# A change to a kernel

A Trainium2 kernel in raw Bass for eight cores. Each change is traced through the code before it is run; then its result is given, and at the end why.

## The inputs

From the reference program:

~~~python
D_MODEL = 1024
BATCH = 8
SEQ = 2048
DEPTH = 1
DEC_BATCH = 128
DEC_SEQ = 4
PAST_LEN = 16384
PAGE_SIZE = 128
N_META = 16
MIX_WIDTH = D_MODEL
POOL_WIDTH = MIX_WIDTH // 2
POOL_WINDOWS = (2, 4, 8, 16)
POOL_GROUPS = len(POOL_WINDOWS)
POOL_GC = POOL_WIDTH // POOL_GROUPS
POOL_CTX = max(POOL_WINDOWS) - 1
MLSTM_WIDTH = MIX_WIDTH - POOL_WIDTH
N_HEADS = 4
HEAD_DIM = MLSTM_WIDTH // N_HEADS
CHUNK = 64
D_FF = 4 * D_MODEL
EPS = 1e-6
IN_COLS = POOL_WIDTH + 4 * MLSTM_WIDTH + 2 * N_HEADS
kernel_name = "hymba_pool_mlstm_decoder_step"
def setup_inputs(seed: int = 0) -> dict:
    key = jax.random.key(seed)
    ks = jax.random.split(key, 20)
    f32 = jnp.float32
    nrm = lambda k, s, sc: jax.random.normal(k, s, f32) * sc
    b_forget = jnp.linspace(3.0, 6.0, N_HEADS)[None, :] + nrm(ks[9], (DEPTH, N_HEADS), 0.1)
    b_input = nrm(ks[10], (DEPTH, N_HEADS), 0.1)
    return {
        'x_prompt': nrm(ks[0], (BATCH, SEQ, D_MODEL), 1.0),
        'x_sample': nrm(ks[1], (DEC_BATCH, DEC_SEQ, D_MODEL), 1.0),
        'state_pool': nrm(ks[2], (DEPTH, DEC_BATCH, POOL_CTX, POOL_WIDTH), 1.0),
        'state_C': nrm(ks[3], (DEPTH, DEC_BATCH, N_HEADS, HEAD_DIM, HEAD_DIM), 0.3),
        'state_n': nrm(ks[4], (DEPTH, DEC_BATCH, N_HEADS, HEAD_DIM), 0.3),
        'state_m': nrm(ks[5], (DEPTH, DEC_BATCH, N_HEADS), 0.5),
        'meta_tokens': nrm(ks[6], (N_META, D_MODEL), 1.0),
        'norm1': 1.0 + nrm(ks[7], (DEPTH, D_MODEL), 0.05),
        'w_in': nrm(ks[8], (DEPTH, D_MODEL, IN_COLS), D_MODEL ** -0.5),
        'b_gate': jnp.concatenate([b_input, b_forget], axis=-1),
        'w_pool': nrm(ks[11], (DEPTH, POOL_GROUPS, POOL_GC, POOL_GC), POOL_GC ** -0.5),
        'pool_scale': 1.0 + nrm(ks[12], (DEPTH, POOL_WIDTH), 0.1),
        'head_gain': 1.0 + nrm(ks[13], (DEPTH, N_HEADS, HEAD_DIM), 0.05),
        'w_out': nrm(ks[14], (DEPTH, MIX_WIDTH, D_MODEL), MIX_WIDTH ** -0.5),
        'norm2': 1.0 + nrm(ks[15], (DEPTH, D_MODEL), 0.05),
        'w_up': nrm(ks[16], (DEPTH, D_MODEL, D_FF), D_MODEL ** -0.5),
        'w_down': nrm(ks[17], (DEPTH, D_FF, D_MODEL), D_FF ** -0.5),
        'norm_f': 1.0 + nrm(ks[18], (D_MODEL,), 0.05),
    }
~~~

## The kernel

This version passes the check below. Parts that the changes do not touch are left out, as marked.

~~~python
import numpy as np
import concourse.bass as bass
import concourse.mybir as mybir
from contextlib import ExitStack
from concourse.bass_utils import run_bass_kernel_spmd
F32 = mybir.dt.float32
BF16 = mybir.dt.bfloat16
ALU = mybir.AluOpType
AF = mybir.ActivationFunctionType
NCORES = 8
D = 1024
SEQ = 2048
NT = 16
# ... lines 14 to 17 left out
QSC = float(128 ** -0.5)
# ... lines 19 to 25 stand in the diff
S_SLOT = 13
for _t in range(NT):
    _n = _t + 2
# ... lines 29 to 35 stand in the diff
        M_SEQ += [('nv', SAMP), ('nt', SAMP)]
# ... lines 37 to 40 left out
NM = {k: n for n, k in enumerate(M_SEQ)}
N0 = {k: n for n, k in enumerate(T0_SEQ)}
N1 = {k: n for n, k in enumerate(T1_SEQ)}
# ... lines 44 to 50 left out
SD = {w: n + 1 for n, w in enumerate(['wsm0', 'wsm1', 'wsm2', 'wsm3', 'kwm', 'kws', 'qss', 'n1a', 'pr0', 'pr1', 'pr2', 'pr3',
                                      'dn', 'zs0', 'zs1', 'zs2', 'zs3', 'd1', 'd2', 'd3', 'r2', 's1', 's3',
# ... lines 53 to 59 stand in the diff
FILL = {}
for _t in range(NT):
# ... lines 62 to 71 left out
for _t in range(NT):
# ... lines 73 to 76 left out
UP_SAMP = 112
UP_P7 = 116
U_ALL = 132
def pair_block(m):
    return (m // 16, m % 16) if m < UP_SAMP else (7, m - UP_P7)
# ... lines 82 to 96 stand in the diff
    nc = bass.Bass("TRN2", target_bir_lowering=False, dynamic_dma_scratch_size=4096)
    te, se, ve, ge, sy = nc.tensor, nc.scalar, nc.vector, nc.gpsimd, nc.sync
    def din(name, shape):
        return nc.dram_tensor(name, list(shape), F32, kind="ExternalInput").ap()
    def dout(name, shape):
        return nc.dram_tensor(name, list(shape), F32, kind="ExternalOutput").ap()
    xp = din("xp", [SEQ, D]); xs = din("xs", [64, D]); meta = din("meta", [16, D])
    spool = din("spool", [128, 4 * 16 * 19])
# ... lines 105 to 109 left out
    yp = dout("yp", [SEQ, D]); ys = dout("ys", [64, D])
    pool_p = dout("pool_p", [128, 4, 15]); C_p = dout("C_p", [128, 4, 129]); m_p = dout("m_p", [4, 1])
    pool_s = dout("pool_s", [128, 4 * 16 * 19]); C_s = dout("C_s", [128, 64, 128])
    n_s = dout("n_s", [128, 64]); m_s = dout("m_s", [4, 16])
    x2d = nc.dram_tensor("x2d", [17 * 128, D], F32, kind="Internal").ap()
# ... lines 115 to 121 stand in the diff
        off = {}
        def sb(name, shape, dt=F32, at=None):
            n = 1
            for s in shape[1:]:
                n *= s
            size = n * (4 if dt == F32 else 2)
            o = base[0] if at is None else at
            t = nc.alloc_sbuf_tensor_at(name, list(shape), dt, offset=o, align_bytes=2 if dt == BF16 else 4)
            if at is None:
                base[0] = o + ((size + 31) // 32) * 32
            assert o + size <= top, (name, o + size)
            off[name] = o
            return t
# ... lines 135 to 138 left out
        def S(name):
            if name not in sems:
                sems[name] = es.enter_context(nc.semaphore("s_" + name))
            return sems[name]
# ... lines 143 to 149 left out
        hgB = sb("hgB", [128, 512]); gcols = sb("gcols", [128, 21])
# ... lines 151 to 154 left out
        xt = [sb("xt%d" % i, [128, D]) for i in range(4)]
        stat = sb("stat", [128, 12]); st1, st2, stf = stat[:, 0:2], stat[:, 2:4], [stat[:, 4 + 4 * i:8 + 4 * i] for i in range(2)]
        xn2T = [sb("xn2T%d" % i, [128, 8, 256], BF16) for i in range(2)]
        rr = [sb("rr%d" % i, [128, 512]) for i in range(2)]
        ast = [sb("ast%d" % i, [128, 2, 4, 128], BF16) for i in range(2)]
        vtS = sb("vtS", [80, 4, 130], BF16); ktm = sb("ktm", [80, 4, 128], BF16); wsm = sb("wsm", [80, 17, 4])
        decS = sb("decS", [128, 4, 16]); qss = sb("qss", [128, 4, 64], BF16); PtS = sb("PtS", [64, 4, 64], BF16)
        numC = sb("numC", [128, 4, 64]); Zs = sb("Zs", [128, 4, 64], BF16); ogs = sb("ogs", [64, 512])
        colS = sb("colS", [80, 12]); colSw = sb("colSw", [64, 20]); C0b = sb("C0b", [128, 8, 128], BF16)
# ... lines 164 to 167 left out
        kT = [sb("kT%d" % i, [128, 4, 128], BF16) for i in range(2)]
        vt = [sb("vt%d" % i, [128, 4, 130], BF16) for i in range(2)]
        og = [sb("og%d" % i, [128, 512]) for i in range(2)]
        utile = [sb("utile%d" % i, [128, 4, 143]) for i in range(2)]
        Wa = sb("Wa", [128, 4, 143]); Wb = sb("Wb", [128, 3, 143])
        zt = [sb("zt%d" % i, [128, 4, 128], BF16) for i in range(2)]
        Dt = sb("Dt", [128, 4, 128]); RB = sb("RB", [128, 4, 128])
        gx = [sb("gx%d" % i, [36, 2, 128]) for i in range(2)]; rowsP = sb("rowsP", [4, 5, 128])
# ... lines 176 to 178 left out
        FM = [sb("FM%d" % i, [4, 2, 128]) for i in range(2)]
        colL = [sb("colL%d" % i, [128, 12]) for i in range(3)]; colW = [sb("colW%d" % i, [128, 16]) for i in range(2)]
        dec = [sb("dec%d" % i, [128, 4]) for i in range(2)]
# ... lines 182 to 186 left out
        Us = sb("Us", [128, 64, 19], at=e6); Usa = sb("Usa", [128, 64, 19], at=e6 + 4864); Usb = sb("Usb", [128, 48, 19], at=e6 + 9728)
# ... lines 188 to 191 left out
        Dts = sb("Dts", [64, 4, 64], at=e5); RBs = sb("RBs", [128, 4, 64], at=e5 + 1024); kwm = sb("kwm", [80, 4, 128], BF16, at=e5 + 2048)
        xnTs = sb("xnTs", [128, 8, 80], BF16, at=e5 + 3072); qTs = sb("qTs", [128, 4, 64], BF16, at=e5 + 4352)
        kTs = sb("kTs", [128, 4, 80], BF16, at=e5 + 4864)
        rowsS = sb("rowsS", [4, 5, 128], at=off["xn2T1"]); den8 = sb("den8", [64, 8], at=e5 + 7104)
        pb = ((mix_base + 63) // 64) * 64
# ... lines 197 to 202 stand in the diff
        kz = [sb("kz%d" % i, [64, 4, 128], BF16, at=off['wup2'] + 2048 + 1024 * i) for i in range(2)]
        AA_, EMN_, WS_, MR_, LF_ = range(5)
# ... lines 205 to 207 left out
        def m_bank(w, t):
            return PM[NM[(w, t)] % 2]
        def h4(ap):
# ... lines 211 to 220 stand in the diff
            return 80 if t == SAMP else 128
        def pe_program():
            def free_a(w, t):
                n = NA[(w, t)]
                if n >= 2:
                    te.wait_ge(S('a%d_drained' % (n % 2)), n // 2)
            def filled_a(ins, w, t):
                ins.then_inc(S('a%d_filled' % (NA[(w, t)] % 2)), 1)
            def free_m(w, t):
                n = NM[(w, t)]
                if n >= 2:
                    te.wait_ge(S('m%d_drained' % (n % 2)), n // 2)
            def filled_m(ins, w, t):
                ins.then_inc(S('m%d_filled' % (NM[(w, t)] % 2)), 1)
# ... lines 235 to 248 left out
            def fm(w, t):
                n, X, b = width(t), x_of(t), a_bank(w, t)
                if w == 'q' and t == SAMP:
                    n = 64
                free_a(w, t)
                te.wait_ge(S('w_in_' + w), 16)
                for c in range(4):
                    for k in range(8):
                        ins = te.matmul(b[:, c * 128:c * 128 + n], lhsT=INPROJ[w][:, k, c * 128:(c + 1) * 128], rhs=X[:, k, 0:n],
                                        start=k == 0, stop=k == 7)
                filled_a(ins, w, t)
# ... lines 260 to 289 left out
            def fill(t, place):
                for m in range(M_FIRST[(t, place)], M_FIRST[(t, place)] + FILL[t][place]):
                    up(m)
# ... lines 293 to 319 left out
            def state(t):
                if t == SAMP:
# ... lines 322 to 324 left out
                    te.wait_ge(S('pset'), PSET['vtS'])
                else:
                    te.wait_ge(S('t1_drained'), N1[('kT', t)] + 1)
                K_, V_ = (kwm, vtS) if t == SAMP else (kw, vt[t % 2])
                for w, h0 in (('c01', 0), ('c23', 2)):
                    free_m(w, t)
# ... lines 331 to 336 stand in the diff
                free_a('pool', t)
# ... lines 338 to 388 left out
            te.wait_ge(S('a%d_drained' % (NA[('k', SAMP)] % 2)), NA[('k', SAMP)] // 2 + 1)
            for h in range(4):
                ins = te.transpose(out=T1[0:80, h * 128:(h + 1) * 128], in_=kTs[:, h, :], identity=ident_bf[:])
            ins.then_inc(S('t1_filled'), 1)
# ... lines 393 to 402 stand in the diff
# ... lines 403 to 427 left out
            for t in range(NT):
# ... lines 429 to 434 left out
# ... lines 435 to 450 stand in the diff
# ... lines 451 to 488 left out
            for n in range(17):
                t = DOWN[n]
                rows_ = 64 if t == SAMP else 128
                av = a_view(n)
                for half in range(2):
                    d = 2 * n + half
# ... lines 495 to 504 stand in the diff
                if 2 <= n < 10:
                    sample_state(n - 2)
        def a_view(n):
            if DOWN[n] == SAMP:
                return aTl[n % 3][:].rearrange("p f c -> p (f c)")[:, 0:2048].rearrange("p (f c) -> p f c", c=64)
            return aTl[n % 3][:]
        def act_program():
            def A(out, in_, func, **kw):
                return se.activation(out=out, in_=in_, func=func, **kw)
            def own(ins):
                own.n += 1
                return ins.then_inc(S('act'), 1)
            own.n = 0
            def after_own(ins):
                ins._wait_ge(S('act'), own.n)
                return ins
# ... lines 521 to 525 left out
            def m_filled(w, t):
                n = NM[(w, t)]
                se.wait_ge(S('m%d_filled' % (n % 2)), n // 2 + 1)
            def m_drained(ins, w, t):
                ins.then_inc(S('m%d_drained' % (NM[(w, t)] % 2)), 1)
# ... lines 531 to 545 left out
            def softplus(t):
                n = width(t)
                g_ = gx_of(t)
                se.wait_ge(S('gate'), NG[('TT', t)])
                own(A(g_[32:36, 1, 0:n], g_[32:36, 1, 0:n], AF.Exp, scale=-1.0))
                after_own(A(g_[32:36, 1, 0:n], g_[32:36, 1, 0:n], AF.Ln, bias=1.0)).then_inc(S('softplus'), 1)
# ... lines 552 to 558 stand in the diff
                se.wait_ge(S('u_filled'), m + 1)
                if m >= 2:
                    se.wait_ge(S('sq_done'), m - 1)
                A(rr[m % 2][:], PU[m % 2][:], AF.Relu).then_inc(S('rr_full'), 1)
            def fill(t, place):
                for m in range(M_FIRST[(t, place)], M_FIRST[(t, place)] + FILL[t][place]):
                    relu(m)
# ... lines 566 to 591 left out
            def o_gate(t):
                n = 64 if t == SAMP else 128
                o_ = ogs if t == SAMP else og[t % 2]
                c = NA[('o', t)]
                se.wait_ge(S('a%d_drained' % (c % 2)), c // 2 + 1)
                own(A(o_[0:n, :], o_[0:n, :], AF.Ln, bias=1.0))
# ... lines 598 to 616 stand in the diff
                if t == S_SLOT + 1:
                    se.wait_ge(S('samp'), SD['mh3'])
                for w, h0 in (('n01', 0), ('n23', 2)):
                    m_filled(w, t)
                    m_drained(A(numS[:, h0:h0 + 2, :], m_bank(w, t)[:, 0:258].rearrange("p (h t) -> p h t", h=2), AF.Copy), w, t)
# ... lines 622 to 660 left out
            A(decr[:, :], rowsS[:, MR_, 0:64].rearrange("h (j t) -> h j t", t=4)[:, :, 3], AF.Exp, scale=-1.0).then_inc(S('decr'), 1)
            gate_exps(SAMP)
            v_evict(1)
# ... lines 664 to 680 stand in the diff
            se.wait_ge(S('spool_in'), 16)
# ... lines 682 to 685 left out
# ... lines 686 to 692 stand in the diff
# ... lines 693 to 696 left out
            for t in range(NT):
# ... lines 698 to 705 left out
                if n < NT:
                    u_evict(n)
# ... lines 708 to 720 stand in the diff
# ... lines 721 to 739 left out
# ... lines 740 to 746 stand in the diff
# ... lines 747 to 750 left out
                after_own(A(s_[0:rows_, 1:2], s_[0:rows_, 1:2], AF.Exp, scale=-0.5)).then_inc(S('frstd'), 1)
        def dve_program():
# ... lines 753 to 786 left out
            def m_filled(w, t):
                n = NM[(w, t)]
                ve.wait_ge(S('m%d_filled' % (n % 2)), n // 2 + 1)
            def m_drained(ins, w, t):
                ins.then_inc(S('m%d_drained' % (NM[(w, t)] % 2)), 1)
            def m_drained_wait(w, t):
                n = NM[(w, t)]
                ve.wait_ge(S('m%d_drained' % (n % 2)), n // 2 + 1)
# ... lines 795 to 823 left out
            def gate_samp():
# ... lines 825 to 850 left out
                gate(after_gate(tt(rows[:, WS_, 0:n], rows[:, AA_, 0:n], rows[:, LF_, 0:n], ALU.subtract)), 'WSA', SAMP)
# ... lines 852 to 868 stand in the diff
                gate(after_gate(ts(rows[:, AA_, :], rows[:, AA_, :], Mc, ALU.subtract)), 'AAr', t)
# ... lines 870 to 882 left out
            def pt(t):
                m_filled('qk', t)
                ve.wait_ge(S('dt_ready'), t + 1)
                if t >= 1:
                    m_filled('n23', t - 1)
# ... lines 888 to 904 stand in the diff
                    o_ = a[:, 0, :, :].rearrange("p f c -> p (f c)")
                    rr_ = rr[m % 2][:]
                tt(o_, rr_, rr_, ALU.mult).then_inc(S('sq_done'), 1)
            def fill(t, place):
                for m in range(M_FIRST[(t, place)], M_FIRST[(t, place)] + FILL[t][place]):
                    square(m)
# ... lines 911 to 979 left out
# ... lines 980 to 986 stand in the diff
            ve.wait_ge(S('t1_filled'), N1[('kT', SAMP)] + 1)
# ... lines 988 to 993 stand in the diff
                m_drained(ve.tensor_copy(out=Cf[:, h0:h0 + 2, :], in_=m_bank(w, SAMP)[:, 0:258].rearrange("p (h t) -> p h t", h=2)), w, SAMP)
            m_filled('qk', SAMP)
            ve.wait_ge(S('dts_ready'), 2)
            m_drained(tt(PtS[:], h4(m_bank('qk', SAMP)[:])[0:64, :, 0:64], Dts[:], ALU.mult), 'qk', SAMP)
            c = NA[('q', SAMP)]
# ... lines 999 to 1005 stand in the diff
# ... lines 1006 to 1009 left out
            m_drained(after_samp(tt(n1s[:], n1s[:], m_bank('n1', SAMP)[:, 0:64].rearrange("p (h j) -> p h j", h=4), ALU.add)), 'n1', SAMP)
            m_filled('den', SAMP)
            m_drained(ve.tensor_copy(out=den8[:], in_=m_bank('den', SAMP)[0:64, 0:8]), 'den', SAMP)
# ... lines 1013 to 1021 left out
            for t in range(NT):
# ... lines 1023 to 1032 left out
                if n < NT:
# ... lines 1034 to 1039 stand in the diff
                mix_heads(t)
# ... lines 1041 to 1084 left out
            def sample_state(e):
                C_ = C0f[e % 3]
                ve.wait_ge(S('c0f%d' % (e % 3)), 16 * (e // 3 + 1))
                for jj in range(2):
                    j = 2 * e + jj
                    ve.wait_ge(S('cs_filled'), j + 1)
                    for h in range(4):
                        ins = stt(C_[:, jj * 4 + h, :], C_[:, jj * 4 + h, :], decS[:, h, j:j + 1], PS[j % 2][:, h * 128:(h + 1) * 128],
# ... lines 1093 to 1102 stand in the diff
                    ve.wait_ge(S('d_filled'), d + 1)
                    tt(xh, xh, PS[2 + d % 4][0:rows_, :], ALU.add).then_inc(S('d_drained'), 1)
# ... lines 1105 to 1110 left out
        def pool_program():
# ... lines 1112 to 1127 left out
            def window_sums(t):
# ... lines 1129 to 1140 left out
                tt(Wb[:, 2, 15:143], Wa[:, 3, 15:143], Wa[:, 3, 7:135], ALU.add)._wait_ge(S('sums'), 3 * t + 3).then_inc(S('win_sums'), 1)
            def context(t):
                n = NA[('u', t - 1)]
                ge.wait_ge(S('a%d_drained' % (n % 2)), n // 2 + 1)
                if t >= 2:
# ... lines 1146 to 1152 stand in the diff
                n = NA[('q', t)]
                ge.wait_ge(S('a%d_drained' % (n % 2)), n // 2 + 1)
# ... lines 1155 to 1184 left out
            pset(ge.memset(vt[0][:, :, 128:130], 1.0), 'vt0')
# ... lines 1186 to 1192 stand in the diff
            weights(w_out_sb[:, 4:8, :].rearrange("p k c -> p (k c)"), w_out_d[1], 'w_out1')
# ... lines 1194 to 1208 left out
            for t in range(NT):
# ... lines 1210 to 1224 left out
                if t == 1:
                    ge.wait_ge(S('samp'), SD['zs3'])
                    n = NA[('o', SAMP)]
                    ge.wait_ge(S('a%d_filled' % (n % 2)), n // 2 + 1)
# ... lines 1229 to 1236 stand in the diff
                if t == 0:
# ... lines 1238 to 1255 left out
            for j in range(16):
                if j >= 2:
                    ge.wait_ge(S('cs_filled'), j - 1)
                tt(kz[j % 2][:], ktm[0:64, :, :], wsm[0:64, j, :].unsqueeze(2).to_broadcast([64, 4, 128]), ALU.mult).then_inc(S('kz_ready'), 1)
        def sp_program():
            def dma(out, in_, sem):
                sy.dma_start(out=out, in_=in_, allow_slow_non_contiguous=True).then_inc(S(sem), 16)
            def x_load(i):
# ... lines 1264 to 1275 stand in the diff
                sy.wait_ge(S('a%d_drained' % (c % 2)), c // 2 + 1)
                dma(x2d[r0:r0 + n, :], xt[i % 4][0:n, :], 'x2o%d' % (i % 4))
            def x2_free(i):
                sy.wait_ge(S('x2o%d' % (i % 4)), 16 * (i // 4 + 1))
                sy.wait_ge(S('xn_ready'), N0[('x2', SAMP if i == 16 else i)] + 1)
# ... lines 1281 to 1361 stand in the diff
            n = NG[('MPR', NT - 1)]
            sy.wait_ge(S('gate'), n)
            dma(m_p, mpr, 'm_p')
# ... lines 1365 to 1371 stand in the diff
                    sy.wait_ge(S('d_filled'), 2 * (n - 2))
                if t == SAMP:
                    sy.wait_ge(S('ast0_out'), 16 * 30)
# ... lines 1375 to 1398 stand in the diff
                dma(C0f[e][:], sC[:, 8 * e:8 * e + 8, :], 'c0f%d' % e)
            for n in range(17):
                if n + 3 < 17:
# ... lines 1402 to 1417 stand in the diff
                    dma(C_s[:, 8 * e:8 * e + 8, :], C0f[e % 3][:], 'cs_out%d' % (e % 3))
# ... lines 1419 to 1421 left out
            sy.wait_ge(S('m_p'), 16)
# ... lines 1423 to 1495 left out
~~~

## The check

Each version is built for the chip and then run in the instruction-level simulator with its race detector on. The run must end, and the outputs must be finite and agree with the reference within bounds. A version can fail by a data race, a semaphore race, a deadlock, NaN or inf, wrong values, a read of memory that it has not written, or a refusal by the build. The simulator fills memory that was never written with NaN and refuses most reads of bytes that still belong to an earlier tile.

## Change 1, to the kernel above

~~~diff
--- before.py
+++ after.py
@@ -19,7 +19,9 @@
 SAMP = 'S'
 A_SEQ = [('g', SAMP), ('k', SAMP), ('g', 0), ('k', 0), ('g', 1), ('k', 1), ('v', SAMP), ('v', 0), ('v', 1),
          ('q', SAMP), ('q', 0), ('q', 1), ('u', SAMP), ('u', 0), ('u', 1), ('o', SAMP), ('o', 0), ('o', 1)]
-M_SEQ = [('c01', SAMP), ('c23', SAMP), ('qk', SAMP), ('n1', SAMP), ('den', SAMP)]
+M_SEQ = [('cl', SAMP), ('rb', SAMP), ('ds', SAMP), ('cl', 0), ('rb', 0), ('c01', SAMP), ('c23', SAMP), ('qk', SAMP), ('n1', SAMP),
+         ('den', SAMP)]
+EARLY = 4
 T0_SEQ = [('xn', SAMP), ('xn', 0), ('xn', 1), ('xn', 2)]
 T1_SEQ = [('kT', SAMP)]
 C0_SLOTS = range(3, 11)
@@ -29,7 +31,8 @@
     A_SEQ += [(_w, _n) for _w in 'guqkv' if _n < NT]
     A_SEQ += [('c0', _t - 3)] if _t in C0_SLOTS else []
     A_SEQ += [('pool', _t)] + ([('o', _n)] if _n < NT else []) + [('out0', _t), ('out1', _t)]
-    M_SEQ += [(_w, _t) for _w in ('qk', 'n01', 'n23', 'c01', 'c23')]
+    M_SEQ += [(_w, _t) for _w in ('qk', 'n01', 'n23')] + ([('cl', _t + 1), ('rb', _t + 1)] if _t + 1 < EARLY else [])
+    M_SEQ += [(_w, _t) for _w in ('c01', 'c23')]
     T0_SEQ += ([('xn', _t + 3)] if _t + 3 < NT else []) + [('x2', _t)]
     T1_SEQ += [('kT', _t), ('mh', _t)]
     if _t == S_SLOT:
@@ -53,7 +56,7 @@
                                       'mh0', 'mh1', 'mh2', 'mh3'])}
 PSET = {w: n + 1 for n, w in enumerate(['id0', 'ident_bf', 'wg0', 'wga', 'wgb', 'idf0', 'ident_f', 'zeros4', 'mc0', 'mc1', 'mc2',
                                         'maskb', 'ones_bf', 'ones_f', 'vtS', 'vt0', 'vt'])}
-DOWN = list(range(8)) + [SAMP] + list(range(8, 16))
+DOWN = [14, 15] + list(range(8)) + [SAMP] + list(range(8, 14))
 def ev(t):
     return 1 if t == SAMP else t + 2
 PLACES = ('g', 'u', 'k', 'mh', 'out', 'tr', 'x2')
@@ -82,15 +85,14 @@
 def stored_with(m):
     if m < UP_SAMP:
         return m // 2, m % 2
-    if m < UP_P7:
-        return 56 + m - UP_SAMP, 0
-    return 60 + (m - UP_P7) // 2, (m - UP_P7) % 2
+    return 56 + m - UP_SAMP, 0
 def groups_for(i):
     if i < 56:
         return 2 * i + 2
-    if i < 60:
-        return UP_SAMP + i - 55
-    return UP_P7 + 2 * (i - 60) + 2
+    return UP_SAMP + i - 55
+def x_loads(n):
+    b = (n + 2) % 4
+    return (6 if b == 0 else 5) + (n - (2, 3, 4, 5)[b]) // 4
 def ssq_of(t):
     return 15 if t == SAMP else t + 1 + (t > S_SLOT)
 def build_nc():
@@ -115,7 +117,6 @@
     aTd = nc.dram_tensor("aTd", [16, 128, 32, 128], BF16, kind="Internal").ap()
     aTs = nc.dram_tensor("aTs", [128, 32, 64], BF16, kind="Internal").ap()
     rowsd = nc.dram_tensor("rowsd", [17, 4, 4, 128], F32, kind="Internal").ap()
-    decd = nc.dram_tensor("decd", [4, 16], F32, kind="Internal").ap()
     with ExitStack() as es:
         base = [((nc.sbuf_base + 63) // 64) * 64]
         top = 229344
@@ -197,6 +198,7 @@
         wdn = [sb("wdn%d" % u, [128, 4, D], BF16, at=(off['wk'], off['wv'], off['wq'], off['wu'], off['wo'], pb, off['w_out_sb'],
                                                         off['w_out_sb'] + 8192)[u]) for u in range(8)]
         aTl = [sb("aTl%d" % i, [128, 32, 128], BF16, at=pb + 8192 * (i + 1)) for i in range(3)]
+        aT7 = sb("aT7", [128, 2, 32, 128], BF16, at=pb + 8192)
         assert pb + 4 * 8192 <= mix_free
         C0f = [sb("C0f%d" % i, [128, 8, 128], at=off['wup0'] + 4096 * i) for i in range(3)]
         gfB = sb("gfB", [128, D], at=off['wup0'] + 3 * 4096); junk = sb("junk", [128, D], BF16, at=off['wup2'])
@@ -211,10 +213,10 @@
             return ap.rearrange("p (h t) -> p h t", h=4)
         def x_of(t):
             return xnTs if t == SAMP else xnT[t % 2]
+        def rows_in(t):
+            return rowsS if t == SAMP or (t < EARLY and t % 2) else rowsP
         def gx_of(t):
             return gxS if t == SAMP else gx[t % 2]
-        def rows_of(t):
-            return rowsS if t == SAMP else rowsP
         def before(t):
             return S_SLOT if t == SAMP else SAMP if t == S_SLOT + 1 else t - 1
         def width(t):
@@ -331,6 +333,20 @@
                     for h in (h0, h0 + 1):
                         ins = te.matmul(m_bank(w, t)[:, (h - h0) * 129:(h - h0 + 1) * 129], lhsT=K_[:, h, :], rhs=V_[:, h, 0:129])
                     filled_m(ins, w, t)
+            def row_columns(t):
+                n, rows = width(t), rows_in(t)
+                free_m('cl', t)
+                te.wait_ge(S('gate_exps'), ev(t))
+                te.wait_ge(S('pset'), PSET['ident_f'])
+                for q, r in enumerate((AA_, EMN_, WS_)):
+                    ins = te.transpose(out=m_bank('cl', t)[0:n, 4 * q:4 * q + 4], in_=rows[:, r, 0:n], identity=ident_f[0:4, 0:4])
+                filled_m(ins, 'cl', t)
+            def row_spread(t):
+                n, rows = (64 if t == SAMP else 128), rows_in(t)
+                free_m('rb', t)
+                for h in range(4):
+                    ins = te.matmul(m_bank('rb', t)[:, h * 128:h * 128 + n], lhsT=ident_f[0:4, h:h + 1].to_broadcast([4, 128]), rhs=rows[:, MR_, 0:n])
+                filled_m(ins, 'rb', t)
             def pool_mm(t):
                 n = 64 if t == SAMP else 128
                 Z = Zs if t == SAMP else zt[t % 2]
@@ -393,10 +409,19 @@
             tm('v', SAMP)
             tm('v', 0)
             tm('v', 1)
+            row_columns(SAMP)
+            row_spread(SAMP)
+            free_m('ds', SAMP)
+            te.wait_ge(S('decr'), 1)
+            for h in range(4):
+                ins = te.matmul(m_bank('ds', SAMP)[:, h * 16:h * 16 + 16], lhsT=ident_f[0:4, h:h + 1].to_broadcast([4, 128]), rhs=decr[:, :])
+            filled_m(ins, 'ds', SAMP)
             fm('q', SAMP)
+            fm('q', 0)
+            row_columns(0)
+            row_spread(0)
+            fm('q', 1)
             state(SAMP)
-            fm('q', 0)
-            fm('q', 1)
             n = NA[('q', SAMP)]
             te.wait_ge(S('a%d_drained' % (n % 2)), n // 2 + 1)
             free_m('qk', SAMP)
@@ -435,16 +460,21 @@
                 if n < NT:
                     fm('u', n)
                 fill(t, 'u')
+                if t + 1 < EARLY:
+                    row_columns(t + 1)
+                    row_spread(t + 1)
+                    fm('q', n)
                 state(t)
                 if t == S_SLOT + 1:
                     xn_tr('x2', SAMP, 64)
                 if n < NT:
-                    fm('q', n)
+                    if t + 1 >= EARLY:
+                        fm('q', n)
                     fm('k', n)
                     tm('v', n)
-                fill(t, 'k')
                 if t in C0_SLOTS:
                     sample_c0(t - 3)
+                fill(t, 'k')
                 pool_mm(t)
                 mixh_tr(t)
                 if n < NT:
@@ -495,10 +525,13 @@
                     b = PS[2 + d % 4]
                     if d >= 4:
                         te.wait_ge(S('d_drained'), d - 3)
-                    te.wait_ge(S('aT%d' % (n % 3)), 16 * (n // 3 + 1))
+                    if n >= 2:
+                        te.wait_ge(S('aT%d' % (n % 3)), 16 * (n // 3 + (n % 3 == 2)))
                     for f in range(32):
                         if n == 0 and half == 0 and f % 4 == 0:
                             te.wait_ge(S('w_dn%d' % (f // 4)), 16)
+                        if n == 0 and half == 0 and f % 2 == 0:
+                            te.wait_ge(S('sq_done'), UP_P7 + f // 2 + 1)
                         ins = te.matmul(b[0:rows_, :], lhsT=av[:, f, 0:rows_], rhs=wdn[f // 4][:, f % 4, half * 512:(half + 1) * 512],
                                         start=f == 0, stop=f == 31)
                     ins.then_inc(S('d_filled'), 1)
@@ -552,7 +585,7 @@
             def gate_exps(t):
                 n = width(t)
                 se.wait_ge(S('gate'), NG[('ms', t)] if t == SAMP else NG[('MNEG', t)])
-                rows = rows_of(t)
+                rows = rows_in(t)
                 A(rows[:, EMN_, 0:n], rows[:, LF_, 0:n], AF.Exp)
                 A(rows[:, WS_, 0:n], rows[:, WS_, 0:n], AF.Exp).then_inc(S('gate_exps'), 1)
             def relu(m):
@@ -598,19 +631,34 @@
                 after_own(A(o_[0:n, :], o_[0:n, :], AF.Exp, scale=-1.0)).then_inc(S('og_raw'), 1)
             def decays(t):
                 c = colL[t % 3]
-                se.wait_ge(S('rb'), 16 * (t + 1))
-                se.wait_ge(S('cl%d' % (t % 3)), 16 * (t // 3 + 1))
+                if t < EARLY:
+                    m_filled('rb', t)
+                    n = NM[('cl', t)]
+                    se.wait_ge(S('m%d_drained' % (n % 2)), n // 2 + 1)
+                else:
+                    se.wait_ge(S('rb'), 16 * (t - EARLY + 1))
+                    se.wait_ge(S('cl%d' % (t % 3)), 16 * ((t - EARLY) // 3 + 1))
                 if t >= 1:
                     n = NM[('qk', t - 1)]
                     se.wait_ge(S('m%d_drained' % (n % 2)), n // 2 + 1)
-                for h in range(4):
-                    ins = A(Dt[:, h, :], RB[:, h, :], AF.Exp, scale=-1.0, bias=c[:, h:h + 1])
-                ins.then_inc(S('dt_exp'), 1)
                 if t >= 2:
                     n = NM[('c23', t - 2)]
                     se.wait_ge(S('m%d_drained' % (n % 2)), n // 2 + 1)
-                own(A(RB[:], RB[:], AF.Exp, scale=-1.0)._wait_ge(S('dt_exp'), t + 1))
-                after_own(A(dec[t % 2][:], RB[:, :, 127], AF.Copy)).then_inc(S('inter'), 1)
+                if t < EARLY:
+                    if t >= 1:
+                        se.wait_ge(S('qs_ready'), t)
+                    own(A(RB[:], h4(m_bank('rb', t)[:]), AF.Exp, scale=-1.0))
+                    seen = own.n
+                    for h in range(4):
+                        ins = A(Dt[:, h, :], m_bank('rb', t)[:, h * 128:(h + 1) * 128], AF.Exp, scale=-1.0, bias=c[:, h:h + 1])
+                    m_drained(ins, 'rb', t)
+                    A(dec[t % 2][:], RB[:, :, 127], AF.Copy)._wait_ge(S('act'), seen).then_inc(S('inter'), 1)
+                else:
+                    for h in range(4):
+                        ins = A(Dt[:, h, :], RB[:, h, :], AF.Exp, scale=-1.0, bias=c[:, h:h + 1])
+                    ins.then_inc(S('dt_exp'), 1)
+                    own(A(RB[:], RB[:], AF.Exp, scale=-1.0)._wait_ge(S('dt_exp'), t - EARLY + 1))
+                    after_own(A(dec[t % 2][:], RB[:, :, 127], AF.Copy)).then_inc(S('inter'), 1)
             def num_evict(t):
                 if t >= 1:
                     se.wait_ge(S('mixh_ready'), t)
@@ -664,17 +712,20 @@
             a_filled('q', SAMP)
             a_drained(A(qTs[:], h4(a_bank('q', SAMP)[:])[:, :, 0:64], AF.Copy, scale=QSC), 'q', SAMP)
             gate_exps(0)
+            m_filled('rb', SAMP)
+            n = NM[('cl', SAMP)]
+            se.wait_ge(S('m%d_drained' % (n % 2)), n // 2 + 1)
+            bS = h4(m_bank('rb', SAMP)[:])
+            A(RBs[:], bS[:, :, 0:64], AF.Exp, scale=-1.0).then_inc(S('inters'), 1)
+            for h in range(4):
+                ins = A(Dts[:, h, :], bS[0:64, h, 0:64], AF.Exp, scale=-1.0, bias=colS[0:64, h:h + 1])
+            m_drained(ins, 'rb', SAMP)
             q_evict(0)
+            decays(0)
             q_evict(1)
-            gate_exps(1)
             se.wait_ge(S('samp'), SD['kws'])
             A(ktm[:], h4(T1[0:80, 0:512]), AF.Copy).then_inc(S('t1_drained'), 1)
-            se.wait_ge(S('colS'), 16)
-            se.wait_ge(S('rbs'), 16)
-            for h in range(4):
-                ins = A(Dts[:, h, :], RBs[0:64, h, :], AF.Exp, scale=-1.0, bias=colS[0:64, h:h + 1])
-            ins.then_inc(S('dts_exp'), 1)
-            A(RBs[:], RBs[:], AF.Exp, scale=-1.0)._wait_ge(S('dts_exp'), 1).then_inc(S('inters'), 1)
+            gate_exps(1)
             cb(0)
             a_filled('u', SAMP)
             uS = h4(a_bank('u', SAMP)[:])
@@ -686,7 +737,6 @@
             a_drained(A(utile[0][:, :, 0:15], uS[:, :, 65:80], AF.Copy), 'u', SAMP)
             u_evict(0)
             u_evict(1)
-            decays(0)
             o_exp(SAMP)
             o_exp(0)
             o_exp(1)
@@ -708,13 +758,16 @@
                     gate_exps(n)
                 head_rstd(t, 128, colW[t % 2])
                 fill(t, 'u')
+                if t + 1 < EARLY:
+                    decays(t + 1)
                 if n < NT:
                     q_evict(n)
                 if t < NT - 1:
                     cb(t + 1)
-                    decays(t + 1)
                 if n < NT:
                     v_evict(n)
+                if EARLY <= t + 1 < NT:
+                    decays(t + 1)
                 fill(t, 'k')
                 mixt(t)
                 if n < NT:
@@ -740,7 +793,7 @@
             for m in range(M_SEAM, U_ALL):
                 relu(m)
             for n in range(17):
-                i = 17 + n
+                i = n + 2
                 rows_ = 64 if DOWN[n] == SAMP else 128
                 s_ = stf[n % 2]
                 se.wait_ge(S('d_drained'), 2 * n + 2)
@@ -852,17 +905,23 @@
                 gate(after_gate(stt(rows[:, LF_, 0:n], fm[:, 0, 0:n], -1.0, fm[:, 1, 0:n], ALU.mult, ALU.subtract)), 'MNEG', SAMP)
                 gate(after_gate(ts(msr[:, :], r3(rows[:, LF_, 0:64])[:, :, 3], -1.0, ALU.mult)), 'ms', SAMP)
             def gate_rows(t):
-                rows, g_, fm, pf = rowsP, gx[t % 2], FM[t % 2], FM[1 - t % 2]
+                rows, g_, fm, pf = rows_in(t), gx[t % 2], FM[t % 2], FM[1 - t % 2]
                 c = 79 if t == 0 else 127
                 Fc, Mc = pf[:, 0, c:c + 1], pf[:, 1, c:c + 1]
                 ve.wait_ge(S('softplus'), ev(t))
                 if t >= 1:
                     ve.wait_ge(S('gate_exps'), ev(t) - 1)
+                if 1 <= t <= EARLY:
+                    m_filled('rb', SAMP if t == 1 else t - 2)
+                if t == 1:
+                    ve.wait_ge(S('decr'), 1)
+                if t == EARLY + 1:
+                    m_filled('rb', EARLY - 2)
                 gate(stt(rows[:, LF_, :], g_[32:36, 0, :], 0.0, g_[32:36, 1, :], ALU.min, ALU.subtract), 'LF', t)
                 gate(after_gate(ve.tensor_tensor_scan(out=fm[:, 0, :], data0=rows[:, LF_, :], data1=zeros4, initial=Fc,
                                                       op0=ALU.add, op1=ALU.add)), 'FF', t)
-                if t >= 1:
-                    ve.wait_ge(S('rows_out'), 16 * (ev(t) - 1))
+                if t > EARLY:
+                    ve.wait_ge(S('rows_out'), 16 * (t - EARLY))
                 gate(after_gate(tt(rows[:, AA_, :], g_[0:4, 0, :], fm[:, 0, :], ALU.subtract)), 'AA', t)
                 gate(after_gate(ve.tensor_tensor_scan(out=fm[:, 1, :], data0=rows[:, AA_, :], data1=rows[:, AA_, :], initial=Mc,
                                                       op0=ALU.max, op1=ALU.max)), 'MM', t)
@@ -888,17 +947,31 @@
                 m_drained(tt(Pt[:], h4(m_bank('qk', t)[:]), Dt[:], ALU.mult), 'qk', t)
             def kw_(t):
                 ve.wait_ge(S('t1_filled'), N1[('kT', t)] + 1)
-                ve.wait_ge(S('cl%d' % (t % 3)), 16 * (t // 3 + 1))
+                if t < EARLY:
+                    m_drained_wait('cl', t)
+                else:
+                    ve.wait_ge(S('cl%d' % (t % 3)), 16 * ((t - EARLY) // 3 + 1))
                 if t >= 1:
                     m_filled('c23', t - 1)
                 tt(kw[:], h4(T1[:, 0:512]), colL[t % 3][:, 8:12].unsqueeze(2).to_broadcast([128, 4, 128]), ALU.mult).then_inc(S('t1_drained'), 1)
+            def columns(t):
+                m_filled('cl', t)
+                if t >= 3:
+                    ve.wait_ge(S('inter'), t - 2)
+                m_drained(ve.tensor_copy(out=colL[t % 3][:], in_=m_bank('cl', t)[:, 0:12]), 'cl', t)
             def square(m):
                 ve.wait_ge(S('rr_full'), m + 1)
                 i, half = stored_with(m)
                 a = ast[i % 2]
-                if half == 0 and i >= 2:
+                if m == UP_P7:
+                    ve.wait_ge(S('pool_p'), 16)
+                if half == 0 and i >= 2 and m < UP_P7:
                     ve.wait_ge(S('ast%d_out' % (i % 2)), 16 * (i // 2))
-                if m < UP_SAMP or m >= UP_P7:
+                if m >= UP_P7:
+                    c = m - UP_P7
+                    o_ = aT7[:, :, 2 * c:2 * c + 2, :].rearrange("p t f c -> p f t c")
+                    rr_ = rr[m % 2][:].rearrange("p (f t c) -> p f t c", f=2, t=2)
+                elif m < UP_SAMP:
                     o_ = a[:].rearrange("p t f c -> p f t c")[:, 2 * half:2 * half + 2, :, :]
                     rr_ = rr[m % 2][:].rearrange("p (f t c) -> p f t c", f=2, t=2)
                 else:
@@ -980,7 +1053,9 @@
             k_evict(1)
             gate_samp()
             gate_rows(0)
-            ve.wait_ge(S('colS'), 16)
+            m_filled('cl', SAMP)
+            m_drained(ve.tensor_copy(out=colS[:], in_=m_bank('cl', SAMP)[0:80, 0:12]), 'cl', SAMP)
+            m_drained_wait('cl', SAMP)
             ve.wait_ge(S('pset'), PSET['mc2'])
             for h in range(4):
                 samp(ts(wsm[:, :, h], maskcols[:, :], colS[:, 8 + h:9 + h], ALU.mult), 'wsm%d' % h)
@@ -988,6 +1063,9 @@
             kS = h4(T1[0:80, 0:512])
             samp(after_samp(tt(kwm[:], kS, wsm[:, 16, :].unsqueeze(2).to_broadcast([80, 4, 128]), ALU.mult)), 'kwm')
             samp(tt(kws[:], kS[0:64], colS[0:64, 8:12].unsqueeze(2).to_broadcast([64, 4, 128]), ALU.mult), 'kws')
+            m_filled('ds', SAMP)
+            m_drained(ve.tensor_copy(out=decS[:], in_=m_bank('ds', SAMP)[:, 0:64].rearrange("p (h j) -> p h j", h=4)), 'ds', SAMP)
+            columns(0)
             gate_rows(1)
             for w, h0 in (('c01', 0), ('c23', 2)):
                 m_filled(w, SAMP)
@@ -999,7 +1077,7 @@
             ve.wait_ge(S('a%d_drained' % (c % 2)), c // 2 + 1)
             ve.wait_ge(S('inters'), 1)
             samp(tt(qss[:], qTs[:], RBs[:], ALU.mult), 'qss')
-            ve.wait_ge(S('decS_in'), 16)
+            m_drained_wait('ds', SAMP)
             n0v = n0f.rearrange("p (j h) -> p h j", h=4)
             samp(tt(n1s[:], n0v, decS[:], ALU.mult), 'n1a')
             ve.wait_ge(S('samp'), SD['qss'])
@@ -1034,6 +1112,8 @@
                     gate_rows(n)
                 head_scale(t)
                 fill(t, 'u')
+                if t + 1 < EARLY:
+                    columns(t + 1)
                 cf(t)
                 if t == S_SLOT + 1:
                     xn2t(SAMP)
@@ -1093,10 +1173,11 @@
                                   ALU.mult, ALU.add)
                     ins.then_inc(S('cs_drained'), 1)
             for n in range(17):
-                i = 17 + n
+                i = n + 2
                 rows_ = 64 if DOWN[n] == SAMP else 128
                 x_ = xt[i % 4][0:rows_, :]
-                ve.wait_ge(S('x%d' % (i % 4)), 16 * (i // 4 + 1))
+                if n >= 2:
+                    ve.wait_ge(S('x%d' % (i % 4)), 16 * x_loads(n))
                 for half in range(2):
                     d = 2 * n + half
                     xh = x_[:, half * 512:(half + 1) * 512]
@@ -1146,7 +1227,11 @@
                     ge.wait_ge(S('zt_ready'), t - 1)
                 ge.tensor_copy(out=utile[t % 2][:, :, 0:15], in_=utile[(t - 1) % 2][:, :, 128:143]).then_inc(S('ctx'), 1)
             def mask(t):
-                ge.wait_ge(S('dt_exp'), t + 1)
+                if t < EARLY:
+                    n = NM[('rb', t)]
+                    ge.wait_ge(S('m%d_drained' % (n % 2)), n // 2 + 1)
+                else:
+                    ge.wait_ge(S('dt_exp'), t - EARLY + 1)
                 keep(Dt[:], [[0, 4], [1, 128]], ALU.is_ge, 0, -1).then_inc(S('dt_ready'), 1)
             def queries(t):
                 ge.wait_ge(S('inter'), t + 1)
@@ -1186,7 +1271,8 @@
             pset(ge.memset(vt[1][:, :, 128:130], 1.0), 'vt')
             weights(w_pool_sb[:].rearrange("p g c -> p (g c)"), w_pool_d, 'w_pool')
             weights(w_out_sb[:, 0:4, :].rearrange("p k c -> p (k c)"), w_out_d[0], 'w_out0')
-            ge.wait_ge(S('dts_exp'), 1)
+            n = NM[('rb', SAMP)]
+            ge.wait_ge(S('m%d_drained' % (n % 2)), n // 2 + 1)
             D4 = Dts[:].rearrange("p h (j t) -> p h j t", t=4)
             keep(D4, [[0, 4], [-4, 16], [0, 4]], ALU.is_ge, 0, 1).then_inc(S('dts_ready'), 1)
             keep(D4, [[0, 4], [4, 16], [1, 4]], ALU.is_ge, 0, -1)._wait_ge(S('dts_ready'), 1).then_inc(S('dts_ready'), 1)
@@ -1229,8 +1315,6 @@
                     ge.wait_ge(S('pool_s'), 16)
                     ge.wait_ge(S('n_s'), 16)
                     ge.wait_ge(S('m_s'), 16)
-                    ge.wait_ge(S('decd_out'), 16)
-                    ge.wait_ge(S('rows_out'), 16)
                     up_block(5)
                     up_block(6)
                     up_block(7)
@@ -1264,12 +1348,12 @@
                 b = xt[i % 4]
                 if i < NT:
                     dma(b[:], xp[128 * i:128 * i + 128, :], 'x%d' % (i % 4))
-                elif i == NT:
+                else:
                     dma(b[0:64, :], xs[:, :], 'x%d' % (i % 4))
-                else:
-                    t = DOWN[i - 17]
-                    r0, n = (2048, 64) if t == SAMP else (128 * t, 128)
-                    dma(b[0:n, :], x2d[r0:r0 + n, :], 'x%d' % (i % 4))
+            def x2_load(n):
+                t = DOWN[n]
+                r0, rows_ = (2048, 64) if t == SAMP else (128 * t, 128)
+                dma(xt[(n + 2) % 4][0:rows_, :], x2d[r0:r0 + rows_, :], 'x%d' % ((n + 2) % 4))
             def x2_store(t):
                 i, r0, n = (16, 2048, 64) if t == SAMP else (t, 128 * t, 128)
                 c = NA[('out1', t)]
@@ -1281,81 +1365,72 @@
             def a_store(i):
                 a = ast[i % 2]
                 sy.wait_ge(S('sq_done'), groups_for(i))
-                if i < 56 or i >= 60:
-                    g, j = (i // 8, i % 8) if i < 56 else (7, i - 60)
+                if i < 56:
+                    g, j = i // 8, i % 8
                     dma(aTd[2 * g:2 * g + 2, :, 4 * j:4 * j + 4, :].rearrange("t p f c -> p t f c"), a[:], 'ast%d_out' % (i % 2))
                 else:
                     j = i - 56
                     dma(aTs[:, 8 * j:8 * j + 8, :], a[:, 0, :, :].rearrange("p f c -> p (f c)").rearrange("p (f c) -> p f c", c=64),
                         'ast%d_out' % (i % 2))
             def rows_out(t):
-                n = width(t)
                 sy.wait_ge(S('gate_exps'), ev(t))
-                dma(rowsd[ev(t) - 1].rearrange("q h t -> h q t")[:, :, 0:n], rows_of(t)[:, 0:4, 0:n], 'rows_out')
+                dma(rowsd[t].rearrange("q h t -> h q t"), rowsP[:, 0:4, :], 'rows_out')
             def cols_in(t):
-                if t == SAMP:
-                    sy.wait_ge(S('rows_out'), 16)
-                    dma(colS[:], rowsd[0, 0:3].rearrange("q h t -> t (q h)")[0:80], 'colS')
-                else:
-                    sy.wait_ge(S('rows_out'), 16 * ev(t))
-                    if t >= 3:
-                        sy.wait_ge(S('tail'), 6 * (t - 3) + 2)
-                        sy.wait_ge(S('t1_drained'), N1[('kT', t - 3)] + 1)
-                        sy.wait_ge(S('dt_exp'), t - 2)
-                    dma(colL[t % 3][:], rowsd[ev(t) - 1, 0:3].rearrange("q h t -> t (q h)"), 'cl%d' % (t % 3))
+                sy.wait_ge(S('rows_out'), 16 * (t - EARLY + 1))
+                sy.wait_ge(S('tail'), 6 * (t - 3) + 2)
+                sy.wait_ge(S('t1_drained'), N1[('kT', t - 3)] + 1)
+                sy.wait_ge(S('inter'), t - 2)
+                dma(colL[t % 3][:], rowsd[t, 0:3].rearrange("q h t -> t (q h)"), 'cl%d' % (t % 3))
             def rb_in(t):
-                sy.wait_ge(S('rows_out'), 16 * ev(t))
-                if t >= 1:
-                    sy.wait_ge(S('qs_ready'), t)
-                    sy.wait_ge(S('inter'), t)
-                dma(RB[:].rearrange("p h t -> p (h t)"), rowsd[ev(t) - 1, 3].rearrange("h t -> (h t)").partition_broadcast(128), 'rb')
+                sy.wait_ge(S('rows_out'), 16 * (t - EARLY + 1))
+                sy.wait_ge(S('qs_ready'), t)
+                sy.wait_ge(S('inter'), t)
+                dma(RB[:].rearrange("p h t -> p (h t)"), rowsd[t, 3].rearrange("h t -> (h t)").partition_broadcast(128), 'rb')
             dma(xt[3][0:64, :], xs[:, :], 'xs_in')
             dma(xt[3][64:80, :], meta[:, :], 'meta_in')
             x_load(0)
             x_load(1)
-            sy.wait_ge(S('decr'), 1)
-            dma(decd, decr[:], 'decd_out')
-            rows_out(SAMP)
-            cols_in(SAMP)
-            dma(RBs[:], rowsd[0, 3].partition_broadcast(128)[:, :, 0:64], 'rbs')
-            sy.wait_ge(S('decd_out'), 16)
-            dma(decS[:].rearrange("p h j -> p (h j)"), decd.rearrange("h j -> (h j)").partition_broadcast(128), 'decS_in')
+            sy.wait_ge(S('w_in_v'), 16)
+            dma(Us[:].rearrange("p a b -> p (a b)"), spool, 'spool_in')
             sy.wait_ge(S('gate'), NG[('ms', SAMP)])
             dma(m_s, msr[:], 'm_s')
-            dma(Us[:].rearrange("p a b -> p (a b)"), spool, 'spool_in')
-            rows_out(0)
-            cols_in(0)
-            rb_in(0)
+            sy.wait_ge(S('w_in_u'), 16)
+            dma(hgB[:], head_gain.partition_broadcast(128), 'hgB_in')
             x_load(2)
-            dma(hgB[:], head_gain.partition_broadcast(128), 'hgB_in')
-            x_load(3)
-            rows_out(1)
-            cols_in(1)
             n = NM[('n1', SAMP)]
             sy.wait_ge(S('m%d_drained' % (n % 2)), n // 2 + 1)
             dma(n_s, n1s[:].rearrange("p h j -> p (h j)"), 'n_s')
+            x_load(3)
             sy.wait_ge(S('us_ready'), 1)
             dma(pool_s, Us[:].rearrange("p a b -> p (a b)"), 'pool_s')
             stored = 0
             for t in range(NT):
-                if t >= 1 and t + 3 <= 18:
+                if t >= 1 and t + 3 <= 16:
                     x2_free(t - 1)
                     x_load(t + 3)
-                if t + 1 < NT:
+                if t == 14:
+                    x2_free(13)
+                    x2_load(3)
+                if EARLY <= t + 1 < NT:
                     rb_in(t + 1)
                 if t == S_SLOT + 1:
                     x2_store(SAMP)
-                if t + 2 < NT:
+                    dma(pool_p, utile[(NT - 1) % 2][:, :, 128:143], 'pool_p')
+                if t == 15:
+                    x2_free(16)
+                    x2_load(2)
+                if EARLY <= t + 2 < NT:
                     rows_out(t + 2)
                 while groups_for(stored) <= M_FIRST[(t, 'u')] + FILL[t]['u']:
                     a_store(stored)
                     stored += 1
-                if t + 2 < NT:
+                if EARLY <= t + 2 < NT:
                     cols_in(t + 2)
                 while groups_for(stored) <= M_FIRST[(t, 'k')] + FILL[t]['k']:
                     a_store(stored)
                     stored += 1
-                x2_store(t)
+                if t < 14:
+                    x2_store(t)
                 while groups_for(stored) <= M_FIRST[(t, 'x2')] + FILL[t]['x2']:
                     a_store(stored)
                     stored += 1
@@ -1365,7 +1440,6 @@
             n = NM[('c23', NT - 1)]
             sy.wait_ge(S('m%d_drained' % (n % 2)), n // 2 + 1)
             dma(C_p, Cf[:], 'C_p')
-            dma(pool_p, utile[(NT - 1) % 2][:, :, 128:143], 'pool_p')
             def a_load(n):
                 t = DOWN[n]
                 if n >= 3:
@@ -1375,24 +1449,18 @@
                     sy.wait_ge(S('ast1_out'), 16 * 30)
                     dma(a_view(n), aTs, 'aT%d' % (n % 3))
                 else:
-                    c = 4 * (t // 2 + 1) if t < 14 else 34
+                    c = 4 * (t // 2 + 1)
                     sy.wait_ge(S('ast0_out'), 16 * c)
                     sy.wait_ge(S('ast1_out'), 16 * c)
                     dma(aTl[n % 3][:], aTd[t], 'aT%d' % (n % 3))
             n = NA[('out1', NT - 1)]
             sy.wait_ge(S('a%d_filled' % (n % 2)), n // 2 + 1)
-            sy.wait_ge(S('rows_out'), 16 * 17)
-            sy.wait_ge(S('pool_p'), 16)
-            a_load(0)
-            a_load(1)
+            sy.wait_ge(S('rows_out'), 16 * (NT - EARLY))
+            sy.wait_ge(S('m_p'), 16)
             a_load(2)
-            x2_free(15)
-            x_load(19)
-            while stored < 68:
+            while stored < 60:
                 a_store(stored)
                 stored += 1
-            x2_free(16)
-            x_load(20)
             sy.wait_ge(S('u_filled'), U_ALL)
             dma(gfB[:], norm_f.partition_broadcast(128), 'gfB_in')
             for e in range(3):
@@ -1402,16 +1470,16 @@
                     a_load(n + 3)
                     if n >= 1:
                         sy.wait_ge(S('y_out%d' % ((n - 1) % 4)), 16 * ((n - 1) // 4 + 1))
-                        x_load(17 + n + 3)
+                        x2_load(n + 3)
                 if 3 <= n < 8:
                     sy.wait_ge(S('cs_out%d' % (n % 3)), 16 * (n // 3))
                     dma(C0f[n % 3][:], sC[:, 8 * n:8 * n + 8, :], 'c0f%d' % (n % 3))
                 t = DOWN[n]
                 sy.wait_ge(S('y_ready'), n + 1)
                 if t == SAMP:
-                    dma(ys, xt[(17 + n) % 4][0:64, :], 'y_out%d' % (n % 4))
-                else:
-                    dma(yp[128 * t:128 * t + 128, :], xt[(17 + n) % 4][:], 'y_out%d' % (n % 4))
+                    dma(ys, xt[(n + 2) % 4][0:64, :], 'y_out%d' % (n % 4))
+                else:
+                    dma(yp[128 * t:128 * t + 128, :], xt[(n + 2) % 4][:], 'y_out%d' % (n % 4))
                 if 2 <= n < 10:
                     e = n - 2
                     sy.wait_ge(S('cs_drained'), 2 * e + 2)
~~~

### Trace

1. Hunks in order.
   - `M_SEQ` gains cl, rb and ds for SAMP and cl/rb for tiles 0 to 3 (`EARLY = 4`) on the two PM banks.
   - `DOWN` starts with 14, 15; `stored_with`, `groups_for` shrink to 60 stores; `x_loads` is new; `decd` goes.
   - `aT7` overlays `pb + 8192`; `rows_in` alternates rowsP/rowsS.
   - PE gains `row_columns`, `row_spread`, a ds matmul; q moves ahead of state; `fill(t, 'k')` moves after c0; the down waits change.
   - ACT: `decays` reads PSUM for t < 4. DVE: `gate_rows` waits, `columns`, `square` into aT7. Pool: `mask` waits, two waits dropped. SP: DMAs dropped and reordered, `x2_load`.

2. PM numbering: clS 0, rbS 1, dsS 2, cl0 3, rb0 4, c01S 5, c23S 6, qkS 7, n1S 8, denS 9, qk0 10, n01 11, n23 12, cl1 13, rb1 14, c01 15, c23 16. PE prologue order is row_columns(S), row_spread(S), ds, q S, q 0, row_columns(0), row_spread(0), q 1, state(S): the same order. In the loop the printed calls come after `fill(t, 'u')` and before `state(t)`, matching cl, rb, c01, c23. A_SEQ has q S, q 0, q 1 and u, q, k, v, which the moved `fm('q', n)` keeps.

3. Does the prologue close a cycle? ds (n=2) needs `m0_drained` 1, from the DVE's colS copy. cl0 (n=3) needs `m1_drained` 1, from ACT's last Dts exponential, which itself waits for clS drained. rb0 (n=4) needs `m0_drained` 2, the DVE's decS copy, behind kwm and kws. Those need T1, filled before `tm('v', SAMP)`, and no later ACT work. ACT's ktm copy waits for 'kws', which the DVE reaches without it. decays(0) waits for rb0 filled and cl0 drained by `columns(0)`, right after decS. c23S (n=6) needs `m0_drained` 3, from decays(0). Every edge points backwards; no cycle.

4. Slot 0: cl1 (13) needs n01 drained, rb1 (14) needs n23 drained, both from num_evict. c01 (15) needs `columns(1)`, c23 (16) needs decays(1). DVE runs `columns(t + 1)` before `cf(t)`; decays(1) needs qk 0 drained, qs_ready 1 and cl1, all earlier. Slot 2 (cl3 27, rb3 28) repeats it. Slot 3 has no cl/rb, and decays(4) runs after `v_evict` from DMA.

5. Do drained counts from two engines mix? A PM bank is refilled only after its previous drain, so the n-th increment is fixed whichever engine makes it.

6. Row buffers: SAMP rowsS, 0 rowsP, 1 rowsS, 2 rowsP, 3 rowsS, 4 on rowsP. gate_rows(1) overwrites SAMP rows after gate_exps 2, rbS filled and decr. gate_rows(2), (3), (4) wait for rb 0, 1, 2 filled; cl reads precede rb in PE order, and matmuls complete in program order according to the Trainium skill's TensorE page. gate_rows(5) waits `rows_out` 16 before AA; LF_ is row 4, outside the DMA's `0:4`, and EMN's read of it is covered by gate_exps.

7. rowsS lies on `xn2T1`. Can xn2T1 be filled while row 3 is live? Its first natural writer is pair 1, from x2 of tile 2; that transpose comes after tile 2's outputs on PE, hence after row_spread(3) in slot 2. gate_exps(3) precedes that too. The line choosing the xn2T buffer is left out; on the pair numbering this closes.

8. Operands: fp32 transposes use `ident_f[0:4, 0:4]` and write 12 fp32 columns; row_spread selects row h with a step-0 stationary, K = 4, M = 128, N up to 128, inside one 2 KiB bank. Default-start matmuls on disjoint columns clear bits and not data (the Trainium skill's PSUM page). The PE waits gate_exps, as the DMA of all four rows used to. ident_f is covered by the pset wait and decr by `S('decr')`.

9. decays, early: RB is overwritten after qs_ready t; Dt after qk t-1 drained; dec after c23 t-2 drained. The dec copy waits on `seen`, the RB exponential. `mask` waits for rb drained, carried by the last Dt exponential. Late: dt_exp at t=4 is 1 on both sides. rb_in(4) needs inter 4 and qs_ready 4. cl semaphores: t=4 cl1 16, t=5 cl2 16, t=6 cl0 16, t=7 cl1 32, all matching.

10. `columns(3)` rewrites colL[0]. decays(0) is covered by inter 1, and kw_(0), an earlier DVE read, by `m_filled('cl', 3)`: PE waited for kw_(0)'s `t1_drained` in state(0), before it filled cl 3. The tail reader's engine is left out; `tail` for tile 0 belongs two slots back.

11. Down inputs. aT7 is 2 x 8192 bytes, exactly aTl[0] and aTl[1], which `a_view(0)` and `a_view(1)` read. Square m=116 writes f 0:2, m=131 writes f 30:32, both tiles. PE waits sq_done 117 at f=0 and 132 at f=30. n=2 waits aT2 16, n=3 aT0 16 (first load), n=5 aT2 32: correct. a_load(3) waits `d_filled` 2, after tile 14 is read.

12. What lies under aT7? From kT on, offsets are vt 2048, og 4160, utile 8256, Wa 12864, zt 16896, Dt 18944, RB 20992, gx 23040, rowsP 25088, plus a left-out start. Squares from 116 need tile 15's x2, so rr_full follows out1(15) on PE, which consumed those buffers. RB's and the columns' DMAs feed decays(15), also ordered. The one store not consumed by PE is pool_p from utile[1]; `ve.wait_ge(S('pool_p'), 16)` covers it. FM and later names lie past 24576 relative, in aTl[2] or beyond, and a_load(2) waits rows_out 192 and m_p. mpr's address is left out.

13. pool_p now goes out at t=14 after x2_store(SAMP). That waits out1 SAMP drained; PE could fill it only with everything two or more back in A_SEQ drained, including u 15 of slot 13. context(15) writes columns 0:15, disjoint from 128:143.

14. xt: tiles 14 and 15 stay in xt[2] and xt[3], as n=0, 1 use. x2_load(3) into xt[1] follows x2_free(13), with x1 count 5. x2_load(2) into xt[0] follows x2_free(16), whose x2o0 needs 80 from stores 0, 4, 8, 12, SAMP; x0 count is 6 with x_load(16). x2_load(4) waits y_out0, x2_load(6) waits y_out2: buffers match. The sources in x2d were stored long before.

15. Stores: 60, 30 per ast buffer; tile 13 needs 28. `while stored < 60` finishes them. pool_s, n_s and m_s still guard up_block(5); the removed decd and rows waits had no remaining DMA. x_load(3) over xs now follows n1 drained, a later point than xn S.

16. PE's `fill(t, 'k')` after c0: c0 needs k drained. If the DVE evicted k after its own 'k' fill this would block, but those lines are left out. No printed line shows that order.

17. Weighing: no printed line yields a fault. The riskiest new access is square(116) over mixer buffers, closed by rr_full behind out1(15) and the pool_p wait. Remaining doubt is hidden addresses and the moved fill. The forecast is a pass.

Verdict before the run: it passes the check (chance of passing: 75 in 100).

### Result

The version read memory that it had not written, or went out of bounds.

~~~text
RuntimeError: Attempt to read data for sbuf tensor aTl0_159 (id: 122) accessed memory that's potentially conflicting with
  - aT7_162 (line 130, 
~~~

## Trying a fix

The refused read goes through `aTl0`, and the bytes belong to `aT7`; id 122 is the reader's. The text is cut after `line 130, `, which by the line count is the allocation call in `sb`. Both names start at `pb + 8192`. The change makes `square(m)` for m >= 116 write tiles 14 and 15 through `aT7` and drops their `a_load` calls, yet `a_view(0)` still returns `aTl[0][:]` and `a_view(1)` returns `aTl[1][:]`. Nothing writes either name before n = 0 and 1. Step 11 found the addresses equal, but the simulator refuses this read of another tensor's bytes. The repair must read through the name that was written. `a_view` serves both tiles, mending the same slip for `aTl1`; from n = 2 on, `a_load` writes the tensor that the matmul reads.

~~~diff
--- before.py
+++ after.py
@@ -539,4 +539,6 @@
                     sample_state(n - 2)
         def a_view(n):
+            if n < 2:
+                return aT7[:, n, :, :]
             if DOWN[n] == SAMP:
                 return aTl[n % 3][:].rearrange("p f c -> p (f c)")[:, 0:2048].rearrange("p (f c) -> p f c", c=64)
~~~

For n = 0 and 1 the matmuls now read `aT7`, written by `square` and covered by the `sq_done` waits, with the same shape and addresses. `a_load(3)` and `a_load(4)` overwrite whole `aTl` tensors after `d_filled` 2 and 4, before their first reads. No count or space total changes. A later fault may have been hidden in the output stage, chiefly the new x2 loads or mixer buffers beneath `aT7`; their printed waits match, so a pass is likely. Chance of passing: 84 in 100.

The patched version passed the check.

The pass confirms that reading tiles 14 and 15 through `aT7` clears the refusal; the patched version was not run on a chip. The edit moves no byte and adds no wait, so the program does the same as before and only the check is quiet. It gives up no overlap and no part of the change. The pass also bears out the moved `fill(t, 'k')` and the left-out addresses, as far as this check sees them.

## Why change 1 failed

The rule that decides is the check's own: the simulator refuses most reads of bytes that still belong to an earlier tile, these matmul reads among them. Before the change, `a_load(0)` and `a_load(1)` filled the same tensors that the first two down passes read.

On a chip both names resolve to the same addresses, and `S('sq_done'), UP_P7 + f // 2 + 1` orders each write before its read. By the printed code only the checker objects.

The trace in hindsight. Step 11 is where the trace stopped short. It named the writer's tensor and the reader's tensors, then checked only semaphore counts and element coverage, as if equal addresses plus ordering sufficed. The check's text already held the missing rule. Step 12 asked what older data lay under the buffer, not who owned the bytes afterwards. Step 17's "no printed line yields a fault" is false: the printed `a_view` reads tiles 14 and 15 through `aTl`, which nothing had filled for them.

Step 6 rests the order of cl before rb on matmuls completing in program order; that also covers the cl transposes, since the Trainium skill's TensorE page describes a transpose as a MATMUL with transpose mode on. The `rows_out` count of 16 for tile 5 recounts correctly.

To carry over. When a change makes a producer write an overlaid buffer through a new tensor, check that the consumer reads those bytes through that same tensor; matching addresses and a correct semaphore do not satisfy this simulator.
